# A change to a kernel

A Trainium2 kernel in Tile. Each change is traced through the code before it is run; then its result is given, and at the end why.

## The inputs

From the reference program:

~~~python
D_MODEL = 1024
BATCH = 1
SEQ = 512
DEPTH = 2
SB_HEADS = 4
SB_HEAD_DIM = 128
SB_WIDTH = SB_HEADS * SB_HEAD_DIM
SB_BLOCK = 128
SSM_D_INNER = 3 * D_MODEL // 2
SSM_HEAD_DIM = 64
SSM_HEADS = SSM_D_INNER // SSM_HEAD_DIM
SSM_GROUPS = 8
SSM_STATE = 128
SSM_CONV = 4
SSM_CHUNK = 128
SSM_CONV_DIM = SSM_D_INNER + 2 * SSM_GROUPS * SSM_STATE
FFN_HIDDEN = 2816
NORM_EPS = 1e-6
DT_MIN = 1e-3
DT_MAX = 1e-1
IN_WIDTH = 3 * SB_WIDTH + SSM_D_INNER + SSM_CONV_DIM + SSM_HEADS + 2 * D_MODEL
IN_SPLITS = (
    SB_WIDTH,
    2 * SB_WIDTH,
    3 * SB_WIDTH,
    3 * SB_WIDTH + SSM_D_INNER,
    3 * SB_WIDTH + SSM_D_INNER + SSM_CONV_DIM,
    3 * SB_WIDTH + SSM_D_INNER + SSM_CONV_DIM + SSM_HEADS,
    3 * SB_WIDTH + SSM_D_INNER + SSM_CONV_DIM + SSM_HEADS + D_MODEL,
)
kernel_name = "hybrid_stickbreaking_mamba2_macaron"
_drawn_inputs = setup_inputs
def setup_inputs(seed: int = 0) -> dict:
    key = jax.random.key(seed)
    ks = jax.random.split(key, 24)
    def dense(k, shape, fan_in):
        return jax.random.normal(k, shape, jnp.float32) * (fan_in ** -0.5)
    def gain(k, width):
        return 1.0 + 0.02 * jax.random.normal(k, (DEPTH, width), jnp.float32)
    dt = jnp.exp(jax.random.uniform(ks[8], (DEPTH, SSM_HEADS), jnp.float32,
                                    minval=math.log(DT_MIN), maxval=math.log(DT_MAX)))
    dt_bias = dt + jnp.log(-jnp.expm1(-dt))
    a_log = jnp.log(jax.random.uniform(ks[9], (DEPTH, SSM_HEADS), jnp.float32, minval=1.0, maxval=16.0))
    return {
        "x": jax.random.normal(ks[0], (BATCH, SEQ, D_MODEL), jnp.float32),
        "ffn1_norm": gain(ks[1], D_MODEL),
        "ffn1_w_up": dense(ks[2], (DEPTH, D_MODEL, 2 * FFN_HIDDEN), D_MODEL),
        "ffn1_w_down": dense(ks[3], (DEPTH, FFN_HIDDEN, D_MODEL), FFN_HIDDEN),
        "mix_norm": gain(ks[4], D_MODEL),
        "w_in": dense(ks[5], (DEPTH, D_MODEL, IN_WIDTH), D_MODEL),
        "conv_w": dense(ks[6], (DEPTH, SSM_CONV, SSM_CONV_DIM), SSM_CONV),
        "conv_b": 0.02 * jax.random.normal(ks[7], (DEPTH, SSM_CONV_DIM), jnp.float32),
        "dt_bias": dt_bias,
        "a_log": a_log,
        "d_skip": 1.0 + 0.02 * jax.random.normal(ks[10], (DEPTH, SSM_HEADS), jnp.float32),
        "ssm_norm": gain(ks[11], SSM_D_INNER),
        "w_branch_sb": dense(ks[12], (DEPTH, SB_WIDTH, D_MODEL), SB_WIDTH),
        "w_branch_ssm": dense(ks[13], (DEPTH, SSM_D_INNER, D_MODEL), SSM_D_INNER),
        "w_out": dense(ks[14], (DEPTH, D_MODEL, D_MODEL), D_MODEL),
        "ffn2_norm": gain(ks[15], D_MODEL),
        "ffn2_w_up": dense(ks[16], (DEPTH, D_MODEL, 2 * FFN_HIDDEN), D_MODEL),
        "ffn2_w_down": dense(ks[17], (DEPTH, FFN_HIDDEN, D_MODEL), FFN_HIDDEN),
        "final_norm": 1.0 + 0.02 * jax.random.normal(ks[18], (D_MODEL,), jnp.float32),
    }
def setup_inputs(seed=0):
    import zlib
    import numpy as np
    out = dict(_drawn_inputs(seed))
    spreads = {}
    factors = {'ffn1_norm': 4.034,
     'conv_b': 2.958,
     'd_skip': 7.104,
     'ssm_norm': 4.299,
     'ffn2_norm': 5.583,
     'final_norm': 2.906}
    for name, (base, spread) in spreads.items():
        noise = np.random.default_rng([zlib.crc32(name.encode()), seed]).standard_normal(out[name].shape)
        drawn = base * np.exp(spread * noise) if base else spread * noise
        out[name] = __import__('jax').numpy.asarray(drawn.astype(out[name].dtype))
    for name, factor in factors.items():
        out[name] = (out[name] * factor).astype(out[name].dtype)
    return out
~~~

## The kernel

This version passes the check below. Parts that the changes do not touch are left out, as marked.

~~~python
# ... lines 1 to 4 stand in the diff
from concourse.masks import make_identity
F32 = mybir.dt.float32
F32R = mybir.dt.float32r
I32 = mybir.dt.int32
AF = mybir.ActivationFunctionType
ALU = mybir.AluOpType
PSUM = bass.MemoryType.PSUM
DRAM = bass.MemoryType.DRAM
ENGINES = {mybir.EngineType.PE, mybir.EngineType.Activation, mybir.EngineType.DVE, mybir.EngineType.Pool}
P = 128
SEQ = 512
NT = SEQ // P
DM = 1024
KB = DM // P
DEPTH = 2
SBH = 4
SBW = SBH * P
DIN = 1536
GROUPS = 8
HPG = 3
HD = 64
GW = HPG * HD
HEADS = GROUPS * HPG
FFN = 2816
# ... lines 29 to 33 left out
KCONV = 4
OFF_Q, OFF_K, OFF_V = 0, SBW, 2 * SBW
OFF_Z = 3 * SBW
OFF_X = OFF_Z + DIN
OFF_B = OFF_X + DIN
OFF_C = OFF_B + GROUPS * P
OFF_DT = OFF_C + GROUPS * P
OFF_GS = OFF_DT + HEADS
OFF_GM = OFF_GS + DM
G_FFN1, G_MIX, G_FFN2, G_FIN = 0, 8, 16, 24
G_SSM = 32
G_DTB = 44
# ... lines 46 to 62 stand in the diff
        a, b = 2 * p * GW, (2 * p + 1) * GW
        rows += list(range(a, a + P)) + list(range(b, b + P))
# ... lines 65 to 73 stand in the diff
    return 6 if (layer, f) == (0, 1) else 2
def unit_order(layer):
    def ffn(f):
        for s, (j0, j1) in enumerate(SLICES):
            for j in range(j0, j1):
                if j < pairs_from(layer, f):
                    yield (layer, f, "gate", j), KB
                    yield (layer, f, "up", j), KB
                elif j % 2 == 0:
                    for part in SEVEN:
                        yield (layer, f, "pair", j, part), KB
            for m in OUT_ORDER:
                yield (layer, f, "down", s, m), j1 - j0
# ... lines 87 to 100 stand in the diff
        yield (layer, "bssm", m, 0), 6
        yield (layer, "bssm", m, 1), 6
        if i + 2 < KB:
            yield (layer, "bsb", MERGE_ORDER[i + 2]), SBH
    for m in OUT_ORDER:
        yield (layer, "out", m), KB
    yield from ffn(2)
def all_units():
    table, off = {}, 0
    for layer in range(DEPTH):
        for key, n in unit_order(layer):
            table[key] = (off, n)
            if "pair" not in key or key[-1] in STORED:
                off += n * P * P
    return table, off
class Builder:
# ... lines 117 to 119 left out
    ROOM = 3
    def __init__(self, ctx, tc, xT, wflat, par, taps, out):
        self.tc, self.nc = tc, tc.nc
        self.ctx = ctx
        self.xT, self.wflat, self.par, self.taps, self.out = xT, wflat, par, taps, out
        self.units, _ = all_units()
        self.keys = list(self.units)
        self.pos = 0
        self.raw, self.loaded = [], []
# ... lines 129 to 131 left out
        self.sums, self.early, self.summed = {}, {}, 0
        for i, key in enumerate(self.keys):
# ... lines 134 to 141 left out
    def t(self, pool, shape, tag, dtype=F32, bufs=None):
        return pool.tile(list(shape), dtype, tag=tag, name=self.name(tag), bufs=bufs)
    def tables(self, logs):
        if logs and not self.logs:
            self.nc.scalar.preload_act_table_set("natural_log_exp_and_others")
        self.logs = logs
    def spawn(self, gen, wait=0):
        self.side.append([gen, wait])
    def tick(self):
        for task in list(self.side):
            task[1] -= 1
            if task[1] <= 0:
                try:
                    task[1] = next(task[0])
                except StopIteration:
                    self.side.remove(task)
# ... lines 158 to 160 left out
    def take(self, tag):
        while not self.room[tag]:
            yield 1
        self.room[tag] -= 1
        return self.t(self.mp, [P, SEQ], tag, bufs=self.ROOM)
    def give(self, *tags):
        for tag in tags:
            self.room[tag] += 1
# ... lines 169 to 171 left out
    def fetch(self, i):
        key = self.keys[i]
        raw = None
        if "pair" not in key or key[-1] in ("11", "12", "22"):
            raw = self.t(self.wraw, [P, KB * P], "wraw")
# ... lines 177 to 180 left out
        for key in self.early.get(i, ()):
            raw = self.t(self.sx, [P, KB * P], key[-1], bufs=2)
            self.nc.sync.dma_start(raw, self.stored(key[:-1] + ("s1",)))
            self.spawn(self.onto(key, raw), 9)
    def onto(self, key, raw):
        src = self.stored(key[:-1] + ("22" if key[-1] == "s1" else "11",))
        self.nc.gpsimd.dma_start(raw, src, accum_op=ALU.add)
        self.sums[key] = raw
        yield 1
    def add(self, key):
        base = key[:-1]
        if key[-1] == "s2":
            r = self.sums[key] = self.t(self.sx, [P, KB * P], "s2", bufs=1)
            a, b = self.sums[base + ("s1",)], self.sums.pop(base + ("11",))
        else:
            r = a = self.sums[base + ("s2",)]
            b = self.sums.pop(base + ("12",))
        self.nc.vector.tensor_tensor(r, a, b, op=ALU.add)
        yield 1
    def convert(self, i):
        nc = self.nc
        key = self.keys[i]
        n = self.units[key][1] * P
        raw, self.raw[i] = self.raw[i], None
        if key[-1] in ("s1", "s3"):
            raw = self.sums[key] if key[-1] == "s1" else self.sums.pop(key)
        elif key[-1] in ("s2", "s4"):
            raw = self.sums[key[:-1] + ("s2",)]
# ... lines 209 to 228 left out
    def unit(self, *key, ahead=True):
        assert self.keys[self.pos] == key, (self.keys[self.pos], key)
        if ahead:
            self.ahead()
        w = self.loaded[self.pos]
        assert w is not None, key
        self.loaded[self.pos] = None
        self.pos += 1
        return w
    def mm3(self, ps, a, b, start, stop, **kw):
        mm = self.nc.tensor.matmul
        mm(ps, a[0], b[0], start=start, stop=False, **kw)
        mm(ps, a[1], b[0], start=False, stop=False, **kw)
        mm(ps, a[0], b[1], start=False, stop=stop, **kw)
    def dense(self, ps, w, rhs, k0, k1, start=True, stop=True, each=None, base=None):
        for k in range(k0, k1):
            ks = slice((k - (k0 if base is None else base)) * P, (k - (k0 if base is None else base) + 1) * P)
# ... lines 246 to 250 left out
        ps = self.t(self.pmm, [P, SEQ], "mm")
        self.dense(ps, self.unit(*key), rhs, 0, self.units[key][1])
        return ps
    def project(self, *key, swap=False, aside=False):
        ps = self.t(self.pa, [P, SEQ], "pa") if aside else self.t(self.pmm, [P, SEQ], "mm")
        w, normed = self.unit(*key), self.normed
        if swap and not normed and self.scaled_blocks >= KB // 2:
            new = []
            each = self.swapped(new)
            for _ in range(len(self.hx)):
                next(each)
            self.dense(ps, w, self.h, 0, KB, each=each)
            self.h, self.normed = new, True
        else:
            self.dense(ps, w, self.h, 0, KB)
        return ps, normed
# ... lines 267 to 282 left out
    def combine(self, k, gain):
# ... lines 284 to 296 left out
        two = []
# ... lines 298 to 306 left out
    def open_norm(self, tiles, gain):
        self.tt, self.normed, self.scaled_blocks = tiles, False, 0
        self.spawn(self.scale_blocks(gain))
    def split(self, parts, src, scale=None):
        hi, lo = parts
        if scale is None:
            self.nc.scalar.copy(hi, src)
        else:
            self.nc.scalar.activation(hi, src, AF.Copy, scale=scale)
        yield 1
        if scale is None:
            self.nc.vector.tensor_tensor(lo, src, hi.bitcast(F32), op=ALU.subtract)
        else:
            self.nc.vector.scalar_tensor_tensor(lo, src, scale, hi.bitcast(F32), op0=ALU.mult, op1=ALU.subtract)
    def pair(self, pool, tags, shape=(P, SEQ)):
        return tuple(self.t(pool, shape, tag, F32R) for tag in tags)
# ... lines 323 to 336 stand in the diff
        nc, n = self.nc, 2 * P
        raws, w = self.raw, []
        self.raw, self.loaded = [None, None], [None, None]
        for _ in raws:
            w.append((self.t(self.wsp, [P, KB * P], "whi", F32R), self.t(self.wsp, [P, KB * P], "wlo", F32R)))
        ps = [self.t(self.pa, [P, SEQ], "pa") for _ in raws]
        for k in range(KB):
            for i, (raw, (hi, lo)) in enumerate(zip(raws, w)):
                if k % 2 == 0:
                    cs = slice(k * P, k * P + n)
                    nc.scalar.copy(hi[:, cs], raw[:, cs])
                    nc.vector.tensor_tensor(lo[:, cs], raw[:, cs], hi[:, cs].bitcast(F32), op=ALU.subtract)
                if i == 0:
                    for _ in self.norm_split(k, gain):
                        pass
            ks, h = slice(k * P, k * P + P), self.h[k]
            for a, b in ((0, 0), (1, 0), (0, 1)):
                for p, parts in zip(ps, w):
                    nc.tensor.matmul(p, parts[a][:, ks], h[b], start=k + a + b == 0, stop=k == KB - 1 and b == 1)
# ... lines 356 to 362 left out
    def consts(self):
# ... lines 364 to 373 left out
        with self.tc.tile_pool(name="cst_tmp", bufs=1, reuse_waits="tile") as tp:
# ... lines 375 to 385 left out
        for _ in range(3):
# ... lines 387 to 395 left out
        nc.scalar.activation(hi, x, AF.Copy, scale=gain[:, m:m + 1])
# ... lines 397 to 399 left out
    def norm_square(self, m):
# ... lines 401 to 405 left out
        sq = self.tt[m] if self.pos <= 8 else self.t(self.nrm, [P, SEQ], "sq")
        nc.scalar.activation(sq, x, AF.Square)
        yield 1
        nc.vector.tensor_tensor(self.acc, self.acc, sq, op=ALU.add)
# ... lines 410 to 412 left out
        ps = self.t(self.ptr, [P, SEQ], "pt")
        nc.tensor.matmul(ps, self.ones, self.acc, start=True, stop=True)
# ... lines 415 to 417 left out
        nc.scalar.activation(y, ps, AF.Ln, scale=1.0 / DM, bias=self.eps)
        nc.scalar.activation(y, y, AF.Exp, scale=-0.5)
        nc.scalar.activation(v, ps, AF.Identity, scale=1.0 / DM, bias=self.eps)
# ... lines 421 to 425 left out
    def scaled(self, r, ps, scale=None):
        nc = self.nc
        while self.rs is None:
            yield 1
        if scale is None:
            nc.vector.tensor_tensor(r, ps, self.rs, op=ALU.mult)
        else:
            nc.vector.scalar_tensor_tensor(r, ps, scale, self.rs, op0=ALU.mult, op1=ALU.mult)
# ... lines 434 to 451 left out
    def pair_of_blocks(self, base, fp, two):
# ... lines 453 to 458 left out
        def product(ps, part, rhs, cols, start):
            hi, lo = self.unit(*base, part)
            for j in range(2):
                for k in range(n):
                    ks = slice((j * n + k) * P, (j * n + k + 1) * P)
# ... lines 464 to 501 left out
        assert None not in self.diff
# ... lines 503 to 538 left out
    def ending(self, base, act, n, fp):
# ... lines 540 to 542 left out
        def block(m, ps, cols):
# ... lines 544 to 546 left out
            sq = self.t(fp, [P, SEQ], "g", bufs=4)[:, :half]
# ... lines 548 to 553 left out
            acc = self.acc[:, cols]
# ... lines 555 to 583 left out
        for h in range(2):
            cols = slice(h * half, (h + 1) * half)
            for i, m in enumerate(blocks):
# ... lines 587 to 591 left out
                for k in range(n):
                    ks = slice(k * P, (k + 1) * P)
# ... lines 594 to 599 left out
        while half not in squares:
# ... lines 601 to 603 left out
    def ffn(self, layer, f, gain, gain_next):
        tc = self.tc
        with tc.tile_pool(name=f"act{layer}{f}", bufs=8, reuse_waits="tile") as ap, \
                tc.tile_pool(name=f"sx{layer}{f}", bufs=2, reuse_waits="tile") as self.sx, \
                tc.tile_pool(name=f"ffn{layer}{f}", bufs=3, reuse_waits="tile") as fp:
            self.gated = {}
            for s, (j0, j1) in enumerate(SLICES):
                act = []
                last = s == len(SLICES) - 1
                for j in range(j0, j1):
                    if j % 2 == 0:
                        two = self.pair(ap, ("act", "act"), (P, 2 * SEQ))
# ... lines 616 to 653 left out
    def dt_stage(self, layer, ps):
        nc, mp = self.nc, self.mp
# ... lines 656 to 665 left out
        nc.scalar.activation(u, u, AF.Exp, scale=-1.0)
# ... lines 667 to 684 left out
        nc.vector.tensor_tensor_scan(cum, restart.rearrange("p c t -> p (c t)"), adt, 0.0,
                                     op0=ALU.mult, op1=ALU.add)
# ... lines 687 to 691 left out
        for c in range(NT):
            cs = slice(c * P, (c + 1) * P)
            nc.scalar.activation(pack[b[3], cs], cum[b[3], cs], AF.Exp, scale=-1.0,
                                 bias=cum[b[3], (c + 1) * P - 1:(c + 1) * P])
        ec = self.t(mp, [32, NT], "ec", bufs=1)
# ... lines 697 to 699 left out
        ec_d = self.t(self.dr, [HEADS, NT], "ec_d")
        nc.sync.dma_start(ec_d, ec[0:HEADS, :])
        self.ecb = self.t(mp, [P, HEADS, NT], "ecb", bufs=1)
        nc.sync.dma_start(self.ecb, ec_d.partition_broadcast(P))
        yield 3
        nc.vector.tensor_tensor(pack[b[3]], pack[b[3]], dt[b[3]], op=ALU.mult)
# ... lines 706 to 712 stand in the diff
    def transposed(self, src, n=NT):
        pt = self.t(self.ptr, [P, SEQ], "pt")
        for c in range(n):
            cs = slice(c * P, (c + 1) * P)
            self.nc.tensor.transpose(pt[:, cs], src[:, cs], self.ident)
# ... lines 718 to 743 stand in the diff
    def attention(self, h, parts):
        nc, mp = self.nc, self.mp
        while self.attention_on or "k" not in parts:
            yield 1
# ... lines 748 to 755 stand in the diff
            js, qs = slice(j * P, (j + 1) * P), slice(j * P, SEQ)
            while not self.scratch_free:
                yield 1
            slot = bufs[j] = self.scratch_free.pop(0)
            e = self.scratch[:, slot, :n]
            pz = pzs[j] = self.t(self.pa, [P, SEQ], "pa")
            self.mm3(pz[:, :n], (k[0][:, js], k[1][:, js]), (q[0][:, qs], q[1][:, qs]), True, True)
            yield 1 if n < 300 else 2
            self.tables(True)
            nc.scalar.activation(e, pz[:, :n], AF.Abs)
            nc.scalar.activation(e, e, AF.Exp, scale=-1.0)
            nc.scalar.activation(e, e, AF.Ln, bias=1.0)
            yield 2 if n < 300 else 3
            nc.vector.scalar_tensor_tensor(e, pz[:, :n], 0.0, e, op0=ALU.max, op1=ALU.add)
# ... lines 770 to 778 stand in the diff
                yield 1
            pz = pzs[j]
            for i in reversed(range(j, NT)):
                lhs = self.ntri if i == j else self.nones
                for part in sps[i]:
                    nc.tensor.matmul(pz[:, (i - j) * P:n], lhs, part, start=False,
                                     stop=(i == j and part is sps[i][1]), skip_group_check=True)
            yield 1 if n < 300 else 2
            w = self.scratch[:, bufs[j], :n]
            nc.scalar.activation(w, pz[:, :n], AF.Exp)
            yield 1
            self.causal(w[:, :P], ALU.is_gt)
            yield 1
            two = self.pair(mp, [("bT", "cT", "btok", "dec")[j]] * 2, (P, n))
            yield from self.split(two, w)
            self.scratch_free.append(bufs[j])
            ws[j] = two
# ... lines 796 to 798 left out
        self.spawn(weights(3))
        self.spawn(weights(2))
        while 3 not in ws:
            yield 1
        self.spawn(scores(1))
        self.spawn(weights(1))
        while 2 not in ws:
            yield 1
        self.spawn(scores(0))
        self.spawn(weights(0))
        while 0 not in sps:
# ... lines 810 to 888 stand in the diff
        decs, xdts, xws, states = {}, {}, {}, {}
        finished = []
        def heads(ap):
            return ap.rearrange("p (h d) -> p h d", d=HD)
        def wide(ap):
            return ap.unsqueeze(2).to_broadcast([P, HPG, HD])
        def col(band, c):
            return tok[:, c, 32 * band + h0:32 * band + h0 + HPG]
        def span(c):
# ... lines 898 to 904 stand in the diff
            xdts[c] = self.t(mp, [P, HPG, HD], "xdt")
            nc.gpsimd.tensor_tensor(xdts[c], x, wide(col(0, c)), op=ALU.mult)
            for i in range(HPG):
                nc.scalar.activation(dec[:, i, :], cumb[:, i, span(c)], AF.Relu, scale=-1.0,
                                     bias=tok[:, c, 32 + h0 + i:33 + h0 + i])
            nc.scalar.activation(dec, dec, AF.Exp, scale=-1.0)
# ... lines 911 to 913 left out
            nc.gpsimd.tensor_tensor(heads(y[:, c, :]), x, wide(par[:, G_D + h0:G_D + h0 + HPG]), op=ALU.mult)
        def inner(c):
            pc = self.t(self.ptr, [P, SEQ], "pt")
            pu = pc[:, P:P + GW]
            nc.tensor.matmul(pc[:, :P], bt[:, span(c)], ct[:, span(c)], start=True, stop=True)
            if c < NT - 1:
                nc.tensor.matmul(pu, btok[:, c, :], xws[c].rearrange("p h d -> p (h d)"), start=True, stop=True)
                new = states[c] = self.t(mp, [P, GW], "state")
                if c:
                    nc.vector.tensor_tensor(heads(new), heads(states[c - 1]), wide(self.ecb[:, h0:h0 + HPG, c]),
# ... lines 924 to 928 left out
            elif c < NT - 1:
                nc.vector.tensor_tensor(states[c], pu, states[c], op=ALU.add)
        def outer(c):
# ... lines 932 to 934 left out
            if c:
                nc.tensor.matmul(py[:, GW:2 * GW], ct[:, span(c)], states[c - 1], start=True, stop=True)
            yield 2
            yc = y[:, c, :]
            nc.vector.tensor_tensor(yc, py[:, :GW], yc, op=ALU.add)
            if c:
                t1 = self.t(mp, [P, GW], "t1")
                nc.vector.tensor_tensor(heads(t1), heads(py[:, GW:2 * GW]), wide(col(2, c)), op=ALU.mult)
                yield 1
# ... lines 944 to 952 stand in the diff
            finished.append(c)
        self.spawn(prepare(0))
        yield 3
        self.spawn(inner(0))
        self.spawn(prepare(1))
        for c in range(NT):
            yield self.PITCH
            if c < NT - 1:
                self.spawn(inner(c + 1))
            self.spawn(outer(c))
            if c + 2 < NT:
                self.spawn(prepare(c + 2), 1)
            elif c + 2 == NT and g < GROUPS - 1:
                yield 1
# ... lines 967 to 979 stand in the diff
        side = slice(HD * (g % 2), HD * (g % 2) + HD)
        nc.vector.tensor_tensor(yn, y[:, :, :P], rstd.unsqueeze(2).to_broadcast([P, NT, P]), op=ALU.mult)
        for c in range(NT):
            nc.scalar.activation(tail[:, c, side], y[:, c, P:], AF.Copy, scale=rstd[:, c:c + 1])
        self.ssd_on = False
        todo = [(yn, 3 * (g // 2) + g % 2)]
        if g % 2:
            todo.append((tail, 3 * (g // 2) + 2))
        for src, blk in todo:
            yield 3
            pt = self.transposed(src.rearrange("p c d -> p (c d)")).rearrange("p c d -> p (c d)")
            if src is yn:
                self.give("raw")
            yield 1
            gain = par[:, G_SSM + blk:G_SSM + blk + 1]
            hi, lo = self.pair(self.yt, ("yt", "yt"))
            nc.scalar.activation(hi, pt, AF.Copy, scale=gain)
            yield 1
            nc.vector.scalar_tensor_tensor(lo, pt, gain, hi.bitcast(F32), op0=ALU.mult, op1=ALU.subtract)
            self.y_ssm[blk] = (hi, lo)
        self.groups_left -= 1
    def sigma(self, ps, r, spill=None):
        yield 1
        self.tables(False)
        self.nc.scalar.activation(r, ps, AF.Tanh, scale=0.5)
# ... lines 1005 to 1010 left out
        while r.name not in self.gated:
            yield 1
        self.nc.vector.scalar_tensor_tensor(r, r, 1.0, ps, op0=ALU.add, op1=ALU.mult)
    def merge(self, ps, gs, gm, mg):
        yield from self.gated_part(ps, gm)
        self.nc.vector.tensor_tensor(gs, gs, gm, op=ALU.add)
        yield 1
        two = self.pair(mg, ("mhi", "mlo"))
# ... lines 1019 to 1022 left out
        self.nc.vector.scalar_tensor_tensor(x, ps, 0.5, x, op0=ALU.mult, op1=ALU.add)
        yield from self.x_final(m, gain)
    def mixer(self, layer):
        nc, tc = self.nc, self.tc
        self.y_sb, self.y_ssm = [], [None] * (DIN // P)
# ... lines 1028 to 1032 left out
        for i in range(4):
            while i == 3 and self.scaled_blocks < KB // 2:
                self.tick()
            first.append(self.project(layer, *order[i], swap=i == 3, aside=i < 2))
        xd, self.xd = self.xd, None
        self.xpool.__exit__(None, None, None)
        with ExitStack() as mix:
            enter = mix.enter_context
            branches = ExitStack()
            self.yo = branches.enter_context(
                tc.tile_pool(name=f"yo{layer}", bufs=SBH, side="right", reuse_waits="tile"))
            self.yt = branches.enter_context(
                tc.tile_pool(name=f"yt{layer}", bufs=24, side="right", reuse_waits="tile"))
            gp = enter(tc.tile_pool(name=f"gates{layer}", bufs=2, reuse_waits="tile"))
            gates, self.gated = {}, {}
            self.gd = self.t(self.dr, [2 * EARLY, P, SEQ], "gd")
            def open_gate(t, m):
                ps, _ = self.project(layer, t, m)
                r = self.t(gp, [P, SEQ], t)
                self.spawn(self.sigma(ps, r, self.gd[2 * m + (t == "gm")] if m < EARLY else None))
                return r
            def branch_sb(m):
                self.spawn(self.gated_part(self.product(self.y_sb, layer, "bsb", m), gates[m][0]))
# ... lines 1056 to 1067 stand in the diff
                    if t == "k":
                        self.spawn(self.attention(h, parts[h]), 8 + h if h < 2 else 0)
                self.conv = self.t(self.mp, [P, NCONV], "conv", bufs=1)
# ... lines 1071 to 1084 stand in the diff
            with tc.tile_pool(name=f"mg{layer}", bufs=KB, reuse_waits="tile") as mg, \
                    tc.tile_pool(name=f"gr{layer}", bufs=2, reuse_waits="tile") as gr:
                self.merged = []
                def refill(i):
                    m = MERGE_ORDER[i]
                    gates[m] = [self.t((gp, gr)[i // 2 % 2], [P, SEQ], t) for t in ("gs", "gm")]
                    for r, src in zip(gates[m], self.gd[2 * m:2 * m + 2]):
                        nc.sync.dma_start(r, src)
                        self.gated[r.name] = True
                def merge(i, ps):
                    yield from self.merge(ps, *gates.pop(MERGE_ORDER[i]), mg)
# ... lines 1096 to 1099 left out
                for i, m in enumerate(MERGE_ORDER):
                    ps = self.t(self.pmm, [P, SEQ], "mm")
                    self.dense(ps, self.unit(layer, "bssm", m, 0), self.y_ssm, 0, 6, stop=False)
                    self.dense(ps, self.unit(layer, "bssm", m, 1), self.y_ssm, 6, 12, start=False)
# ... lines 1104 to 1127 left out
    def build(self):
        nc, tc, enter = self.nc, self.tc, self.ctx.enter_context
        self.cst = enter(tc.tile_pool(name="cst", bufs=1))
        self.nrm = enter(tc.tile_pool(name="nrm", bufs=1))
        self.hp = enter(tc.tile_pool(name="hp", bufs=KB))
        self.wraw = enter(tc.tile_pool(name="wraw", bufs=3))
        self.wsp = enter(tc.tile_pool(name="wsp", bufs=3))
        self.dr = enter(tc.tile_pool(name="dr", bufs=2, space=DRAM))
        self.pmm = enter(tc.tile_pool(name="pmm", bufs=4, space=PSUM))
        self.pa = enter(tc.tile_pool(name="pa", bufs=2, space=PSUM))
        self.ptr = enter(tc.tile_pool(name="ptr", bufs=2, space=PSUM))
# ... lines 1139 to 1146 left out
        for _ in range(8):
# ... lines 1148 to 1152 left out
        for layer in range(DEPTH):
# ... lines 1154 to 1162 left out
def decoder(tc, xT, wflat, par, taps, out):
    with ExitStack() as ctx:
        with tc.manual_schedule(engines=ENGINES):
            Builder(ctx, tc, xT, wflat, par, taps, out).build()
def lay_out(inputs):
    import numpy as np
    a = {k: np.asarray(v) for k, v in inputs.items()}
    table, total = all_units()
    flat = np.empty(total, np.float32)
    rows = ssm_rows()
    for layer in range(DEPTH):
        w_in = a["w_in"][layer]
# ... lines 1175 to 1181 stand in the diff
                if key[-1] not in STORED:
                    continue
                r0, c0 = {"11": (0, 0), "12": (DM // 2, 0), "s1": (0, FFN), "22": (DM // 2, FFN)}[key[-1]]
                c0 += key[3] * P
                w = a[f"ffn{key[1]}_w_up"][layer][r0:r0 + DM // 2]
                blk = np.concatenate([w[:, c0:c0 + P], w[:, c0 + P:c0 + 2 * P]])
            elif kind in ("gate", "up"):
                w = a[f"ffn{key[1]}_w_up"][layer]
                c0 = key[3] * P + (FFN if kind == "up" else 0)
                blk = w[:, c0:c0 + P]
            elif kind == "down":
                j0, j1 = SLICES[key[3]]
# ... lines 1194 to 1204 stand in the diff
            elif kind == "bsb":
                blk = a["w_branch_sb"][layer][:, key[2] * P:(key[2] + 1) * P]
            elif kind == "bssm":
                r0 = key[3] * 6 * P
                blk = w_ssm[r0:r0 + 6 * P, key[2] * P:(key[2] + 1) * P]
            else:
                rows_out = [k * P + r for k in MERGE_ORDER for r in range(P)]
                blk = a["w_out"][layer][rows_out, key[2] * P:(key[2] + 1) * P]
            off, _ = table[key]
            dst = flat[off:off + n * P * P].reshape(P, n, P)
            dst[...] = blk.reshape(n, P, P).transpose(1, 0, 2)
    par = np.zeros((DEPTH, P, NPAR), np.float32)
    taps = np.zeros((DEPTH, P, NCONV), np.float32)
    for layer in range(DEPTH):
        p = par[layer]
        p[:, G_FFN1:G_FFN1 + KB] = a["ffn1_norm"][layer].reshape(KB, P).T
        p[:, G_MIX:G_MIX + KB] = a["mix_norm"][layer].reshape(KB, P).T
        p[:, G_FFN2:G_FFN2 + KB] = a["ffn2_norm"][layer].reshape(KB, P).T
# ... lines 1223 to 1239 stand in the diff
        p[:, G_D:G_D + HEADS] = a["d_skip"][layer]
    xT = np.ascontiguousarray(a["x"][0].T).reshape(KB, P, SEQ)
    return {"xT": xT, "wflat": flat, "par": par, "taps": taps}
def kernel(**inputs):
    import numpy as _np
    import concourse.bacc as _bacc
    import concourse.tile as _tile
    from concourse import mybir as _mybir
    from concourse.bass_utils import run_bass_kernel_spmd as _run
    nc = _bacc.Bacc("TRN2", target_bir_lowering=False, num_devices=1)
    arrays, args = {}, []
    for name, a in lay_out(inputs).items():
        a = _np.ascontiguousarray(a)
        arrays[f"in_{name}_dram"] = a
        args.append(nc.dram_tensor(f"in_{name}_dram", a.shape, _mybir.dt.from_np(a.dtype), kind="ExternalInput").ap())
    out = nc.dram_tensor("out_0_dram", (KB, P, SEQ), _mybir.dt.float32, kind="ExternalOutput").ap()
# ... lines 1256 to 1260 left out
~~~

## The check

Each version is built for the chip and then run in the instruction-level simulator with its race detector on. The run must end, and the outputs must be finite and agree with the reference within bounds. A version can fail by a data race, a semaphore race, a deadlock, NaN or inf, wrong values, a read of memory that it has not written, or a refusal by the build. The simulator fills memory that was never written with NaN and refuses most reads of bytes that still belong to an earlier tile. Tile gives a tile its slot at its first write; tiles of one tag take their slots in the order in which the code first writes them, while other ready work may be reordered; a deadlock over slots is found when the kernel is built.

## Change 1, to the kernel above

~~~diff
--- before.py
+++ after.py
@@ -1,4 +1,5 @@
 from contextlib import ExitStack
+from functools import partial
 import concourse.bass as bass
 import concourse.tile as tile
 from concourse import mybir
@@ -46,17 +47,37 @@
 G_ALOG = G_DTB + 1
 G_D = G_ALOG + 1
 NPAR = G_D + HEADS
-GROUP_ORDER = (3, 4, 0, 1, 2)
 EARLY = 6
-GATE_AT = {1: "gs", 3: "gm"}
 MERGE_ORDER = tuple(range(EARLY, KB)) + tuple(range(EARLY))
 OUT_ORDER = tuple(i // 2 + KB // 2 * (i % 2) for i in range(KB))
-NCONV = GROUPS * 4 * (KCONV + 1)
-def group_cols(g):
-    x0, z0 = OFF_X + g * GW, OFF_Z + g * GW
-    b0, c0 = OFF_B + g * P, OFF_C + g * P
-    return (list(range(x0, x0 + GW)) + list(range(z0, z0 + GW))
-            + list(range(b0, b0 + P)) + list(range(c0, c0 + P)))
+TAPS = KCONV + 1
+NCONV = (DIN // P + 2 * GROUPS) * TAPS
+def group_steps():
+    gates = iter([(t, m) for m in range(EARLY) for t in ("gs", "gm")])
+    for p in range(GROUPS // 2):
+        a, b = 2 * p, 2 * p + 1
+        if p == 0:
+            steps = [("z", p), ("b", a), 1, ("c", a), ("x", 0), 1, ("x", 1), ("x", 2), 1, ("b", b), ("c", b), 1]
+        else:
+            steps = [("b", a), ("c", a), 1, ("x", 3 * p), ("x", 3 * p + 1), ("z", p), ("x", 3 * p + 2), p < 3,
+                     ("b", b), ("c", b), p < 2, p < 2]
+            if p == 3:
+                steps[2] = 0
+        for step in steps:
+            if step in (0, 1):
+                if step:
+                    yield next(gates)
+            else:
+                yield step
+    yield from gates
+    for m in range(EARLY, KB):
+        yield "gs", m
+        yield "gm", m
+def conv_at(kind, i):
+    if kind == "x":
+        return OFF_X + i * P, i * TAPS
+    at = (OFF_B, OFF_C)[kind == "c"] + i * P
+    return at, (DIN // P + GROUPS * (kind == "c") + i) * TAPS
 def ssm_rows():
     rows = []
     for p in range(GROUPS // 2):
@@ -65,9 +86,11 @@
         rows += list(range(a + P, a + GW)) + list(range(b + P, b + GW))
     return rows
 def qkv_order():
-    yield from (("q", 0), ("k", 0), ("q", 1), ("k", 1), ("v", 0), ("v", 1))
+    yield from (("q", 0), ("k", 0), ("q", 1), ("k", 1))
+    for u in range(NT):
+        yield "v", u
     for h in range(2, SBH):
-        yield from (("q", h), ("k", h), ("v", h))
+        yield from (("q", h), ("k", h))
         if h == SBH - 2:
             yield "dt", None
 def pairs_from(layer, f):
@@ -87,14 +110,12 @@
     yield from ffn(1)
     for t, h in qkv_order():
         yield ((layer, "dt") if t == "dt" else (layer, t, h)), KB
-    for g in range(GROUPS):
-        for i, c in enumerate(GROUP_ORDER):
-            yield (layer, "grp", g, c), KB
-            if g < EARLY and i in GATE_AT:
-                yield (layer, GATE_AT[i], g), KB
-    for m in range(EARLY, KB):
-        yield (layer, "gs", m), KB
-        yield (layer, "gm", m), KB
+    for kind, i in group_steps():
+        if kind == "z":
+            for u in range(NT):
+                yield (layer, "z", i, u), 2 * 2 * GW // P
+        else:
+            yield (layer, kind, i), KB
     for m in MERGE_ORDER[:2]:
         yield (layer, "bsb", m), SBH
     for i, m in enumerate(MERGE_ORDER):
@@ -323,14 +344,14 @@
     def opening_loads(self):
         nc, n = self.nc, 2 * P
         self.raw = [self.t(self.wraw, [P, KB * P], "wraw") for _ in range(2)]
-        def weights(queue, i, cs):
+        def weights(i, cs):
             off, _ = self.units[self.keys[i]]
             src = self.wflat[off:off + KB * P * P].rearrange("(p f) -> p f", p=P)
-            queue.dma_start(self.raw[i][:, cs], src[:, cs])
+            nc.sync.dma_start(self.raw[i][:, cs], src[:, cs])
         nc.scalar.dma_start(self.pars[0], self.par[0])
         for m in range(0, KB, 2):
             for i in range(2):
-                weights(nc.sync if m else nc.scalar, i, slice(m * P, m * P + n))
+                weights(i, slice(m * P, m * P + n))
                 nc.sync.dma_start(self.x[m + i], self.xT[m + i])
         nc.scalar.dma_start(self.pars[1], self.par[1])
     def opening(self, gain):
@@ -706,7 +727,7 @@
         yield 3
         pt = self.transposed(pack)
         yield 1
-        self.tok = self.t(mp, [P, NT, P], "tok", bufs=1)
+        self.tok = self.t(self.nrm, [P, NT, P], "sq")
         nc.vector.tensor_copy(self.tok, pt)
         self.give("raw", "raw", "cv", "cv")
         self.dt_done = True
@@ -718,26 +739,38 @@
         return pt[:, :n * P].rearrange("p (c d) -> p c d", d=P)
     def qkv_parts(self, t, ps, normed, parts):
         scale = P ** -0.5 if t == "q" else None
-        if normed and t != "v":
+        if normed:
             two = self.pair(self.yt, ("yt", "yt"))
             yield from self.split(two, ps, scale)
             parts[t] = two
             return
         r = yield from self.take("raw")
-        if normed:
-            self.nc.scalar.copy(r, ps)
-        else:
-            yield from self.scaled(r, ps, scale)
-        yield 4 if t == "v" else 2
-        if t == "v":
-            r = self.transposed(r)
-            yield 2
-            two = self.pair(self.yt, ("yt", "yt"), (P, NT, P))
-        else:
-            two = self.pair(self.yt, ("yt", "yt"))
+        yield from self.scaled(r, ps, scale)
+        yield 2
+        two = self.pair(self.yt, ("yt", "yt"))
         yield from self.split(two, r)
         self.give("raw")
         parts[t] = two
+    def by_tokens(self, done, n, *key):
+        assert self.normed
+        ps = []
+        for u in range(NT):
+            w = self.unit(*key, u)
+            for c in range(NT):
+                if u == 0:
+                    ps.append(self.t(self.pmm, [P, SEQ], "mm")[:, :n])
+                for k in range(2):
+                    ks, cs = slice(k * n, (k + 1) * n), slice(c * P, (c + 1) * P)
+                    self.mm3(ps[c], [t[:, cs] for t in self.h[2 * u + k]], [t[:, ks] for t in w],
+                             u + k == 0, u == NT - 1 and k == 1)
+                    if n == SEQ or c % 2 == 0 or k == 0:
+                        self.tick()
+                if u == NT - 1:
+                    self.spawn(done(c, ps[c]))
+    def v_part(self, c, ps):
+        two = self.pair(self.yt, ("yt", "yt"))
+        yield from self.split(two, ps)
+        self.v[c] = two
     def causal(self, ap, op):
         self.nc.gpsimd.affine_select(out=ap, in_=ap, pattern=[[1, P]], compare_op=op, fill=0.0,
                                      base=0, channel_multiplier=-1)
@@ -748,8 +781,12 @@
         self.attention_on = True
         yield 1
         q, k = parts["q"], parts["k"]
-        at = [sum(SEQ - i * P for i in range(j)) for j in range(NT + 1)]
-        spt = [self.t(mp, [P, at[NT]], "xz", F32R) for _ in range(2)]
+        rest = self.t(mp, [P, 2, SEQ - P], "xs", F32R, bufs=3)
+        short = self.t(mp, [P, 2, P], "short", F32R, bufs=1)
+        spt = []
+        for i in range(2):
+            long = self.t(mp, [P, SEQ + 2 * P], "xs", F32R, bufs=3)
+            spt.append([long[:, :SEQ], rest[:, i, :], long[:, SEQ:], short[:, i, :]])
         pzs, sps, ws, bufs, ready = {}, {}, {}, {}, set()
         def scores(j):
             n = SEQ - j * P
@@ -770,9 +807,9 @@
             yield 1
             self.causal(e[:, :P], ALU.is_gt)
             yield 1
-            yield from self.split([s[:, at[j]:at[j] + n] for s in spt], e)
+            yield from self.split([s[j] for s in spt], e)
             yield 2 if n < 300 else 3
-            sps[j] = [s[:, at[j]:at[j] + n] for s in spt]
+            sps[j] = [s[j] for s in spt]
         def weights(j):
             n = SEQ - j * P
             while j not in sps:
@@ -810,79 +847,101 @@
             yield 1
         yield 1
         self.attention_on = False
-        while len(ws) < NT or "v" not in parts:
+        while len(ws) < NT or len(self.v) < NT:
             yield 1
         yield 2
-        v = parts["v"]
         po = self.t(self.ptr, [P, SEQ], "pt")
         for j in range(NT):
-            self.mm3(po[:, j * P:], (v[0][:, j, :], v[1][:, j, :]), ws[j], j == 0, j == NT - 1,
+            self.mm3(po[:, j * P:], [t[:, h * P:(h + 1) * P] for t in self.v[j]], ws[j], j == 0, j == NT - 1,
                      skip_group_check=True)
         yield 2
         two = self.pair(self.yo, ("ohi", "olo"))
         yield from self.split(two, po)
         self.y_sb.append(two)
-    def conv_block(self, g, c, ps, proj):
+    def opened(self):
+        while len(self.y_sb) < SBH or not self.dt_done:
+            yield 1
+        self.tables(False)
+    def conv_block(self, kind, i, ps):
         nc, mp = self.nc, self.mp
         r = yield from self.take("raw")
         u = yield from self.take("cv")
-        early = len(self.y_sb) < SBH or not self.dt_done
-        src, scale = u, 1.0
-        if c == 2:
-            if early:
-                nc.vector.tensor_copy(u, ps)
-            else:
-                src = ps
-            scale = 0.5
-            yield 1
-        else:
-            k0 = (g * 4 + (0, 1, None, 2, 3)[c]) * (KCONV + 1)
-            tap = [self.conv[:, k0 + i:k0 + i + 1] for i in range(KCONV + 1)]
-            nc.scalar.activation(u, ps, AF.Identity, scale=tap[KCONV - 1], bias=tap[KCONV])
-            yield 2
-            for i in range(1, KCONV):
-                nc.vector.scalar_tensor_tensor(u[:, i:], ps[:, :SEQ - i], tap[KCONV - 1 - i], u[:, i:],
-                                               op0=ALU.mult, op1=ALU.add)
-                yield 1
-            yield 1
-        while len(self.y_sb) < SBH or not self.dt_done:
-            yield 1
-        self.tables(False)
-        nc.scalar.activation(r, src, AF.Tanh, scale=scale)
+        _, k0 = conv_at(kind, i)
+        tap = [self.conv[:, k0 + j:k0 + j + 1] for j in range(TAPS)]
+        nc.scalar.activation(u, ps, AF.Identity, scale=tap[KCONV - 1], bias=tap[KCONV])
+        yield 2
+        for j in range(1, KCONV):
+            nc.vector.scalar_tensor_tensor(u[:, j:], ps[:, :SEQ - j], tap[KCONV - 1 - j], u[:, j:],
+                                           op0=ALU.mult, op1=ALU.add)
+            yield 1
+        yield 1
+        yield from self.opened()
+        nc.scalar.activation(r, u, AF.Tanh)
         yield 1
         if self.cumb is None:
             self.load_cum(0)
-        if "xz" not in proj:
-            proj["xz"] = self.t(mp, [P, NT, 2 * GW], "xz")
-            proj["bT"] = self.t(mp, [P, SEQ], "bT")
-            proj["cT"] = self.t(mp, [P, SEQ], "cT")
-            proj["btok"] = self.t(mp, [P, NT - 1, P], "btok")
-        dst = proj["bT"] if c == 3 else proj["cT"] if c == 4 else u
-        nc.vector.scalar_tensor_tensor(dst, r, 1.0, src, op0=ALU.add, op1=ALU.mult)
+        dst = u
+        if kind != "x":
+            dst = self.ssm[i][kind] = self.t(mp, [P, SEQ], kind + "T")
+        nc.vector.scalar_tensor_tensor(dst, r, 1.0, u, op0=ALU.add, op1=ALU.mult)
         yield 2
-        if c < 3:
+        if kind == "x":
+            p, i = divmod(i, 3)
             pt = self.transposed(dst)
             yield 1
-            nc.scalar.activation(proj["xz"][:, :, c * P:(c + 1) * P], pt, AF.Copy, scale=0.5 if c == 2 else 1.0)
-            yield 1
-        elif c == 3:
+            for g in (2 * p, 2 * p + 1):
+                a, b = max(i * P, g % 2 * GW), min((i + 1) * P, (g % 2 + 1) * GW)
+                if a < b:
+                    if "x" not in self.ssm[g]:
+                        while not self.room["xs"]:
+                            yield 1
+                        self.room["xs"] -= 1
+                        self.ssm[g]["x"] = self.t(mp, [P, NT, GW], "xs", bufs=3)
+                    nc.scalar.activation(self.ssm[g]["x"][:, :, a - g % 2 * GW:b - g % 2 * GW],
+                                         pt[:, :, a - i * P:b - i * P], AF.Copy, scale=0.5)
+                    self.ssm[g]["x", i] = True
+            yield 1
+        elif kind == "b":
             pt = self.transposed(dst, NT - 1)
             yield 1
-            nc.scalar.copy(proj["btok"], pt)
+            tok = self.t(mp, [P, NT - 1, P], "btok")
+            nc.scalar.copy(tok, pt)
+            self.ssm[i]["btok"] = tok
         self.give("raw", "cv")
-        proj["done"].add(c)
+    def z_part(self, p, c, ps):
+        nc = self.nc
+        while not self.room["z"]:
+            yield 1
+        self.room["z"] -= 1
+        z = self.t(self.mp, [P, 2 * GW], "z", bufs=NT)
+        if len(self.y_sb) < SBH or not self.dt_done:
+            nc.scalar.copy(z, ps)
+            yield from self.opened()
+            r = yield from self.take("raw")
+            nc.scalar.activation(r[:, :2 * GW], z, AF.Tanh, scale=0.5)
+            yield 1
+            nc.vector.scalar_tensor_tensor(z, r[:, :2 * GW], 1.0, z, op0=ALU.add, op1=ALU.mult)
+            self.give("raw")
+        else:
+            self.tables(False)
+            nc.scalar.activation(z, ps, AF.Tanh, scale=0.5)
+            yield 1
+            nc.vector.scalar_tensor_tensor(z, z, 1.0, ps, op0=ALU.add, op1=ALU.mult)
+        for g in (2 * p, 2 * p + 1):
+            self.ssm[g]["z", c] = z[:, g % 2 * GW:(g % 2 + 1) * GW]
     def load_cum(self, g):
         self.cumb = self.t(self.mp, [P, HPG, SEQ], "cumb", bufs=1)
         self.nc.sync.dma_start(self.cumb, self.cum_d[g * HPG:(g + 1) * HPG, :].partition_broadcast(P))
-    def ssd_group(self, layer, g, proj):
+    def ssd_group(self, layer, g):
         nc, mp, tok = self.nc, self.mp, None
         par = self.pars[layer]
         h0 = g * HPG
-        while self.ssd_on or not {0, 1, 3, 4} <= proj["done"]:
+        proj = self.ssm[g]
+        while self.ssd_on or not {"c", "btok", ("x", g % 2), ("x", 1 + g % 2)} <= set(proj):
             yield 1
         tok = self.tok
         self.ssd_on = True
-        xz, bt, ct, btok = (proj[k] for k in ("xz", "bT", "cT", "btok"))
+        xs, bt, ct, btok = (proj[k] for k in ("x", "b", "c", "btok"))
         cumb = self.cumb
         y = self.t(mp, [P, NT, GW], "y", bufs=1)
         ss = self.t(mp, [P, NT], "ss")
@@ -898,7 +957,7 @@
             return slice(c * P, (c + 1) * P)
         def prepare(c):
             dec = decs[c] = self.t(mp, [P, HPG, P], "dec")
-            x = heads(xz[:, c, :GW])
+            x = heads(xs[:, c, :])
             if c < NT - 1:
                 xws[c] = self.t(mp, [P, HPG, HD], "xw")
                 nc.gpsimd.tensor_tensor(xws[c], x, wide(col(3, c)), op=ALU.mult)
@@ -944,9 +1003,11 @@
                 nc.gpsimd.tensor_tensor(yc, yc, t1, op=ALU.add)
             else:
                 yield 1
-            while 2 not in proj["done"]:
+            while ("z", c) not in proj:
                 yield 1
-            nc.gpsimd.tensor_tensor(yc, yc, xz[:, c, GW:], op=ALU.mult)
+            nc.gpsimd.tensor_tensor(yc, yc, proj["z", c], op=ALU.mult)
+            if g % 2:
+                self.give("z")
             yield 2
             sq = self.t(mp, [P, GW], "t1")
             nc.scalar.activation(sq, yc, AF.Square, accum_out=ss[:, c:c + 1])
@@ -967,13 +1028,14 @@
                 self.load_cum(g + 1)
         while len(finished) < NT:
             yield 1
+        self.give("xs")
         yield 1
         nc.vector.tensor_scalar(ss, ss, 1.0 / GW, EPS, op0=ALU.mult, op1=ALU.add)
         rstd = self.t(mp, [P, NT], "gny")
         self.rsqrt_small(ss, rstd)
         yield 2
         if g % 2 == 0:
-            self.tail = self.t(mp, [P, NT, P], "tail", bufs=1)
+            self.tail = self.t(self.nrm, [P, NT, P], "acc")
         tail = self.tail
         yn = yield from self.take("raw")
         yn = yn.rearrange("p (c d) -> p c d", d=P)
@@ -1056,12 +1118,17 @@
             with tc.tile_pool(name=f"mp{layer}", bufs=2, reuse_waits="tile") as self.mp:
                 self.attention_on, self.ssd_on, self.dt_done = False, False, False
                 self.groups_left, self.cumb = GROUPS, None
-                self.room = {"raw": self.ROOM, "cv": self.ROOM}
+                self.room = {"raw": self.ROOM, "cv": self.ROOM, "xs": 3, "z": NT}
+                self.v, self.ssm = {}, [{} for _ in range(GROUPS)]
                 self.scratch, self.scratch_free = self.t(self.mp, [P, HPG, SEQ], "cumb", bufs=1), list(range(HPG))
                 parts = [{} for _ in range(SBH)]
                 for i, (t, h) in enumerate(order):
                     if t == "dt":
                         self.spawn(self.dt_stage(layer, self.project(layer, "dt")[0]))
+                        continue
+                    if t == "v":
+                        if h == 0:
+                            self.by_tokens(self.v_part, SEQ, layer, "v")
                         continue
                     ps, normed = first[i] if i < len(first) else self.project(layer, t, h)
                     self.spawn(self.qkv_parts(t, ps, normed, parts[h]))
@@ -1071,14 +1138,14 @@
                 nc.sync.dma_start(self.conv, self.taps[layer])
                 nc.vector.tensor_scalar(self.conv, self.conv, 0.5, None, op0=ALU.mult)
                 for g in range(GROUPS):
-                    proj = {"done": set()}
-                    for i, c in enumerate(GROUP_ORDER):
-                        self.spawn(self.conv_block(g, c, self.project(layer, "grp", g, c)[0], proj))
-                        if g < EARLY and i in GATE_AT:
-                            open_gate(GATE_AT[i], g)
-                    self.spawn(self.ssd_group(layer, g, proj))
-                for m in range(EARLY, KB):
-                    gates[m] = [open_gate(t, m) for t in ("gs", "gm")]
+                    self.spawn(self.ssd_group(layer, g))
+                for kind, i in group_steps():
+                    if kind == "z":
+                        self.by_tokens(partial(self.z_part, i), 2 * GW, layer, "z", i)
+                    elif kind in ("gs", "gm"):
+                        gates.setdefault(i, []).append(open_gate(kind, i))
+                    else:
+                        self.spawn(self.conv_block(kind, i, self.project(layer, kind, i)[0]))
                 for m in MERGE_ORDER[:2]:
                     branch_sb(m)
                 self.flush()
@@ -1175,7 +1242,6 @@
         w_ssm = a["w_branch_ssm"][layer][rows]
         dt_w = np.zeros((DM, 4, 32), np.float32)
         dt_w[:, :, :HEADS] = w_in[:, None, OFF_DT:OFF_DT + HEADS]
-        grp = [w_in[:, group_cols(g)] for g in range(GROUPS)]
         for key, n in unit_order(layer):
             kind = key[1] if key[1] not in (1, 2) else key[2]
             if kind == "pair":
@@ -1194,11 +1260,17 @@
                 blk = a[f"ffn{key[1]}_w_down"][layer][j0 * P:j1 * P, key[4] * P:(key[4] + 1) * P]
             elif kind == "dt":
                 blk = dt_w.reshape(DM, P)
-            elif kind in ("q", "k", "v"):
-                c0 = {"q": OFF_Q, "k": OFF_K, "v": OFF_V}[kind] + key[2] * P
+            elif kind in ("q", "k"):
+                c0 = {"q": OFF_Q, "k": OFF_K}[kind] + key[2] * P
                 blk = w_in[:, c0:c0 + P]
-            elif kind == "grp":
-                blk = grp[key[2]][:, key[3] * P:(key[3] + 1) * P]
+            elif kind in ("v", "z"):
+                c0, width = (OFF_V, SBW) if kind == "v" else (OFF_Z + key[2] * 2 * GW, 2 * GW)
+                blk = np.concatenate([w_in[r0:r0 + P, c0 + c:c0 + c + P]
+                                      for r0 in range(2 * key[-1] * P, 2 * (key[-1] + 1) * P, P)
+                                      for c in range(0, width, P)])
+            elif kind in ("x", "b", "c"):
+                c0, _ = conv_at(kind, key[2])
+                blk = w_in[:, c0:c0 + P]
             elif kind in ("gs", "gm"):
                 c0 = (OFF_GS if kind == "gs" else OFF_GM) + key[2] * P
                 blk = w_in[:, c0:c0 + P]
@@ -1223,17 +1295,11 @@
         p[:, G_FIN:G_FIN + KB] = a["final_norm"].reshape(KB, P).T
         p[:, G_SSM:G_SSM + DIN // P] = a["ssm_norm"][layer][rows].reshape(DIN // P, P).T
         cw, cb = a["conv_w"][layer], a["conv_b"][layer]
-        for g in range(GROUPS):
-            cols = group_cols(g)
-            for i, c in enumerate((0, 1, 3, 4)):
-                k0 = (g * 4 + i) * (KCONV + 1)
-                for r in range(P):
-                    col = cols[c * P + r] - OFF_X
-                    if col >= 0:
-                        taps[layer, r, k0:k0 + KCONV] = cw[:, col]
-                        taps[layer, r, k0 + KCONV] = cb[col]
-                    else:
-                        taps[layer, r, k0 + KCONV - 1] = 1.0
+        for kind, n in (("x", DIN // P), ("b", GROUPS), ("c", GROUPS)):
+            for i in range(n):
+                c0, k0 = conv_at(kind, i)
+                taps[layer, :, k0:k0 + KCONV] = cw[:, c0 - OFF_X:c0 - OFF_X + P].T
+                taps[layer, :, k0 + KCONV] = cb[c0 - OFF_X:c0 - OFF_X + P]
         for b in range(4):
             p[32 * b:32 * b + HEADS, G_DTB] = a["dt_bias"][layer]
             p[32 * b:32 * b + HEADS, G_ALOG] = a["a_log"][layer]
~~~

### Trace

1. The diff in order.
   - `group_steps` and `conv_at` replace group projections by x, b, c, z units. `qkv_order` has four `("v", u)` units.
   - `opening_loads` moves weight loads to the sync queue.
   - `tok` goes to `nrm` tag "sq", `tail` to tag "acc".
   - `by_tokens` holds four "mm" PSUM tiles and makes v and z token-major.
   - Attention's `spt` becomes "xs" and "short" tiles.
   - `conv_block` and `z_part` take "xs" and "z" under new rooms.
   - `ssd_group` reads `self.ssm`, and all eight are spawned first.
   - `lay_out` changes weight blocks and taps.

2. Does the unit order match consumption? Both sides iterate `group_steps()`. Gate markers: p=0 has four 1s; p=1 has `1, True, True, True`, four; p=2 has two; p=3 has none. Ten gates, then `yield from gates` gives two, making 12 = 2·EARLY. For v, the mixer calls `by_tokens` once at `h == 0`, which takes units u=0..3 and skips the other three entries. `assert self.keys[self.pos] == key` holds.

3. Weight layout. A v unit concatenates two row blocks by four column blocks, eight 128-row pieces; `ks = slice(k * n, (k + 1) * n)` with n=512 picks row block 2u+k. A z unit has 2·3 = 6 pieces, matching `2 * 2 * GW // P` = 6, and n=384. lhsT is h[2u+k][:, cs], 128×128; the output is [tokens, n], at most 512 fp32, one bank. Start is u+k==0, stop u=3,k=1. The four tiles lie in four banks, so interleaved groups do not clear one another's bits; the Trainium skill's PSUM page says `first_mm` clears only its own bank.

4. Is h normalised at that point? The fourth project, k1, has `swap=i == 3`, after a loop until `scaled_blocks` reaches 4, and sets `self.normed = True`. `assert self.normed` holds, so v needs no further scale.

5. v consumers. `self.v[j]` is [128 tokens, 512]; `t[:, h*P:(h+1)*P]` gives K=tokens, M=head dim, against ws[j]. Tag "yt" has 24 slots: q and k of four heads use 16, v uses 8, total 24. `y_ssm` takes slots only after `opened`, when every head has its output.

6. Attention slices. j=0 is `long[:, :512]`, j=1 `rest[:, i, :]` 384, j=2 `long[:, SEQ:]` 256, j=3 `short` 128; all equal SEQ−jP. Three xs tiles per head fill three slots. The next head's first writes wait for the previous head's last matmuls, as the two-slot xz pair did; `attention_on` clears only after sps[0] exists.

7. Is x halved by mistake? `AF.Copy, scale=0.5` now applies to x, and the former 0.5 on z is gone. Taps are halved, so (tanh(u)+1)·u is silu(conv), then halved. z holds (tanh(z/2)+1)·z = 2 silu(z). y is linear in x, including the d_skip term, so y·z is unchanged before the norm.

8. x pieces. Block 0: even group 0:128. Block 1: even 128:192, odd 0:64 from pt 64:128. Block 2: odd 64:192. The required keys `("x", g % 2)` and `("x", 1 + g % 2)` cover even {0,1} and odd {1,2}. Nothing is read unwritten.

9. Taps. x has 12 blocks, b starts at 12, c at 20, times 5: 140 columns = NCONV. `cw[:, ...].T` is [P,4], bias at index 4.

10. Space per partition. Removed: xz 2·6144 = 12288, tok 2048, tail 2048: 16384. Added: xs 3·3072 = 9216, z 4·1536 = 6144, short 1024: 16384. conv shrinks by 80 bytes. The sum does not grow.

11. "sq" and "acc" in `nrm`, one slot each. The mix norm's acc is consumed before h is normalised, thus before dt and `tail`. The next norm's squares come after the mixer's flush. Where `self.acc` is created stands in left-out lines; `[P, NT, P]` has the size of `[P, SEQ]`.

12. Does early work deadlock the mm slots? Before `opened`, z0 is copied into four z tiles at once, freeing its banks. b0, c0, x0 may hold the three raw and cv rooms; x1, x2, b1, c1 may then hold four mm banks, and the next gate's PE write would wait on readers that come after attention. Attention's products use pa and ptr, emitted by ticks. That closes only if attention ends within those projections; z0 adds 24 ticks and the tick lines of `dense` are left out.

13. z1 with room "z". Its four banks wait for `self.give("z")` in group 1's `outer`. x5 follows z1 immediately and needs the bank of z1's c=0. If x5's matmul is emitted before group 1's outer(0), PE waits on a later PE instruction. z1 itself gives 24 ticks, and b2, c2, a gate, x3, x4 stand before it. The hand-set order in `group_steps` spaces this, but PITCH is unseen.

14. Two x blocks waiting for one xs room: x5 could pass `"x" not in self.ssm[g]` while x4 still waits, then replace the tile. Three rooms hold groups 0 to 2, so group 0 must end before x4's transpose. b2's bT, two slots, already needs group 0's reads, and comes earlier. The hazard needs pacing far slower than that.

15. Operands and queues. `z_part` gives DVE one PSUM input; Pool multiplies SBUF y and z only. Sync-queue loads of the opening stay under Tile's waits. Early gates now in `gates` are overwritten by `refill`; later ones keep gs, gm order.

16. Weighing: indices, layouts, scales and space all agree. The remaining exposure is a slot deadlock from emission pacing, with z1's four banks against x5 the riskiest new access; `while not self.room["z"]` keeps the z tiles themselves ordered. No printed line forces the cycle, so the forecast is a pass, with deadlock the likeliest alternative.

Verdict before the run: it passes the check (chance of passing: 69 in 100).

### Result

The version passed the check. It also gave the right result on a Trainium2 chip.

## Why change 1 passed

A near version deadlocked:

~~~text
DeadlockException: Deadlock detected!
Tile cumb_747_4778 (needed by I-4779, InstDMACopy from kernel.py::933) is waiting for a slot of tag 'cumb' of pool 'mp0' (bufs=1); all of that tag's slots are held by cumb_537_3630.
Tile wraw_730_4700 (needed by I-4701, InstDMACopy from kernel.py::198) is waiting for a slot of tag 'wraw' of pool 'wraw' (bufs=3); all of that tag's slots are held by wraw_705_4525, wraw_718_4589, wraw_724_4641.
Tile z_694_4466 (needed by I-4646, InstTensorCopy from kernel.py::334) is waiting for a slot of tag 'z' of pool 'mp0' (bufs=4); all of that tag's slots are held by z_684_4409, z_685_4417, z_686_4439, z_689_4451.
[cut]
~~~

From that version to this one:

~~~diff
--- before.py
+++ after.py
@@ -782,9 +782,10 @@
         yield 1
         q, k = parts["q"], parts["k"]
-        long, rest, short = [], [], self.t(mp, [P, 2, P], "xs", F32R, bufs=3)
-        for _ in range(2):
-            long.append(self.t(mp, [P, SEQ + 2 * P], "xs", F32R, bufs=3))
-            rest.append(self.t(mp, [P, SEQ - P], "z", F32R, bufs=NT))
-        spt = [[long[i][:, :SEQ], rest[i], long[i][:, SEQ:], short[:, i, :]] for i in range(2)]
+        rest = self.t(mp, [P, 2, SEQ - P], "xs", F32R, bufs=3)
+        short = self.t(mp, [P, 2, P], "short", F32R, bufs=1)
+        spt = []
+        for i in range(2):
+            long = self.t(mp, [P, SEQ + 2 * P], "xs", F32R, bufs=3)
+            spt.append([long[:, :SEQ], rest[:, i, :], long[:, SEQ:], short[:, i, :]])
         pzs, sps, ws, bufs, ready = {}, {}, {}, {}, set()
         def scores(j):
~~~

The riskiest place is a slot tag shared by attention and the SSM part. In the near version each head took two "z" tiles (`rest.append(self.t(mp, [P, SEQ - P], "z", ...))`), beside the four that `z_part` makes; `self.room["z"]` counts only the latter.

`z_part` writes `nc.scalar.copy(z, ps)` before `opened()`, so z tiles take slots while heads are unfinished. They are last read in group 1's `outer`, which comes after every head's output. A head whose first write to its "z" tile comes later waits for them, while they wait for it.

The message fits. z_694's waiting copy, by hunk offsets, is `split`'s `copy(hi, src)`, so an attention tile. Holders z_684, z_685, z_686 and z_689 are likely `z_part`'s: a head's two "z" names have a "long" between them, so 684 and 685 are no pair. The cumb wait is likely `load_cum` behind attention's scratch.

The passing version puts `rest` in "xs" and gives `short` its own tag. "xs" is still shared, but `conv_block` makes its x tiles only after `yield from self.opened()`, behind every head. The deciding rule, slots at first write and in code order, comes from the stated check; the message fits it.

The trace in hindsight. Step 12 came nearest, taking z0's early copies "into four z tiles at once", but it treated only the raw and cv rooms and the PSUM banks. Step 6 counted the heads' "xs" tiles and never asked whether x tiles of the same tag could be written before attention ends; `opened()`, quoted in step 5 for "yt", closes that too.

Step 14 is false in "group 0 must end before x4's transpose": `pt = self.transposed(dst)` precedes the `self.room["xs"]` wait, so only the copy into group 3's tile waits.

Steps 11, 12, 13 and 15 rested partly on left-out lines (norm state, `dense`'s ticks, `PITCH`, `refill`'s calls). The pass settles the bank and slot doubts of 12 and 13 for this emission order, and that step 14's replaced tile did no harm here.

To carry over. When a change lets two phases share a slot tag, check that the later phase's first writes come after the earlier phase's last tile is served; a Python room counter protects only the tiles that it counts.
